# A change to a kernel

A Trainium2 kernel in raw Bass. Each change is traced through the code before it is run; then its result is given, and at the end why.

## The inputs

From the reference program:

~~~python
D_MODEL = 1024
BATCH = 1
SEQ = 256
DEPTH = 1
FOURIER_GROUPS = 4
FOURIER_CH = 128
FOURIER_WIDTH = FOURIER_GROUPS * FOURIER_CH
HEAD_DIM = 64
N_Q_HEADS = 8
N_KV_HEADS = 2
GQA_GROUP = N_Q_HEADS // N_KV_HEADS
ATTN_WIDTH = N_Q_HEADS * HEAD_DIM
KV_WIDTH = N_KV_HEADS * HEAD_DIM
MIX_WIDTH = FOURIER_WIDTH + ATTN_WIDTH
IN_WIDTH = FOURIER_WIDTH + ATTN_WIDTH + 2 * KV_WIDTH
WINDOW = 128
Q_BLOCK = 128
N_BUCKETS = 32
MAX_DISTANCE = 128
N_EXPERTS = 32
TOP_K = 4
D_EXPERT = D_MODEL
SWIGLU_ALPHA = 1.702
SWIGLU_LIMIT = 7.0
EXPERT_BLOCK = 256
NORM_EPS = 1e-5
QK_EPS = 1e-6
kernel_name = "hybrid_fnet_swa_moe_encoder"
_drawn_inputs = setup_inputs
def setup_inputs(seed: int = 0) -> dict:
    key = jax.random.key(seed)
    ks = jax.random.split(key, 20)
    f32 = jnp.float32
    nrm = lambda k, shape, scale: jax.random.normal(k, shape, f32) * scale
    return {
        "x": nrm(ks[0], (BATCH, SEQ, D_MODEL), 1.0),
        "norm1": 1.0 + nrm(ks[1], (DEPTH, D_MODEL), 0.02),
        "w_in": nrm(ks[2], (DEPTH, D_MODEL, IN_WIDTH), D_MODEL ** -0.5),
        "q_norm": 1.0 + nrm(ks[3], (DEPTH, HEAD_DIM), 0.02),
        "k_norm": 1.0 + nrm(ks[4], (DEPTH, HEAD_DIM), 0.02),
        "sinks": nrm(ks[5], (DEPTH, N_Q_HEADS), 0.5),
        "rel_bias": nrm(ks[6], (N_BUCKETS, N_Q_HEADS), 0.3),
        "w_fourier": nrm(ks[7], (DEPTH, FOURIER_GROUPS, FOURIER_CH, FOURIER_CH), FOURIER_CH ** -0.5),
        "g_fourier_out": 1.0 + nrm(ks[8], (DEPTH, FOURIER_WIDTH), 0.02),
        "g_attn_out": 1.0 + nrm(ks[9], (DEPTH, ATTN_WIDTH), 0.02),
        "w_out": nrm(ks[10], (DEPTH, MIX_WIDTH, D_MODEL), MIX_WIDTH ** -0.5),
        "norm2": 1.0 + nrm(ks[11], (DEPTH, D_MODEL), 0.02),
        "w_router": nrm(ks[12], (DEPTH, D_MODEL, N_EXPERTS), D_MODEL ** -0.5),
        "b_router": nrm(ks[13], (DEPTH, N_EXPERTS), 0.01),
        "w_gate_up": nrm(ks[14], (DEPTH, N_EXPERTS, D_MODEL, 2 * D_EXPERT), D_MODEL ** -0.5),
        "b_gate_up": nrm(ks[15], (DEPTH, N_EXPERTS, 2 * D_EXPERT), 0.01),
        "w_down": nrm(ks[16], (DEPTH, N_EXPERTS, D_EXPERT, D_MODEL), D_EXPERT ** -0.5),
        "b_down": nrm(ks[17], (DEPTH, N_EXPERTS, D_MODEL), 0.01),
    }
def setup_inputs(seed=0):
    import zlib
    import numpy as np
    out = dict(_drawn_inputs(seed))
    spreads = {}
    factors = {'k_norm': 2.71, 'sinks': 8.0, 'b_gate_up': 8.0, 'b_down': 8.0}
    for name, (base, spread) in spreads.items():
        noise = np.random.default_rng([zlib.crc32(name.encode()), seed]).standard_normal(out[name].shape)
        drawn = base * np.exp(spread * noise) if base else spread * noise
        out[name] = __import__('jax').numpy.asarray(drawn.astype(out[name].dtype))
    for name, factor in factors.items():
        out[name] = (out[name] * factor).astype(out[name].dtype)
    return out
~~~

## The kernel

This version passes the check below. Parts that the changes do not touch are left out, as marked.

~~~python
from contextlib import ExitStack
import concourse.bass as bass
import numpy as np
from concourse import mybir
F32 = mybir.dt.float32
F32R = mybir.dt.float32r
I32 = mybir.dt.int32
ALU = mybir.AluOpType
ACT = mybir.ActivationFunctionType
AX_X = mybir.AxisListType.X
P = 128
SEQ, D = 256, 1024
NT = SEQ // P
KD = D // P
G, FC = 4, 128
FW = G * FC
HD, HQ, HKV = 64, 8, 2
AW, KVW = HQ * HD, HKV * HD
QKV = AW + 2 * KVW
INW = FW + QKV
NB, MAXD, WINDOW = 32, 128, 128
E, TOPK, DE = 32, 4, 1024
SLOTS = 64
PASSES = SEQ // SLOTS
NORM_EPS, QK_EPS = 1e-5, 1e-6
LIMIT, ALPHA = 7.0, 1.702
MASKED = -1e30
TILE = 512
GU_TILES, DN_TILES = 2 * DE // TILE, D // TILE
TILES = GU_TILES + DN_TILES
HALF_K = KD // 2
HALVES = 2 * TILES
# ... lines 33 to 39 stand in the diff
EXT = TOEP + P
CONST = {}
_at = 0
for _name, _n in (("ident", P), ("iota", 2 * SLOTS), ("fold", SLOTS), ("cos_pos", NT * SEQ), ("msin_pos", NT * SEQ), ("cos_ch", FC), ("sin_ch", FC),
                  ("flip", P), ("before", P), ("ones", P), ("bucket", EXT)):
    CONST[_name] = (_at, _at + _n)
    _at += _n
NCONST = _at
def constants():
# ... lines 49 to 52 left out
    put("ident", np.eye(P))
    pos, ch = np.arange(SEQ), np.arange(FC)
    ang = 2 * np.pi * ((pos[:, None] * pos[None]) % SEQ) / SEQ
    rows = lambda a: a.reshape(NT, P, SEQ).transpose(1, 0, 2).reshape(P, NT * SEQ)
    put("cos_pos", rows(np.cos(ang)))
    put("msin_pos", rows(-np.sin(ang)))
    angc = 2 * np.pi * ((ch[:, None] * ch[None]) % FC) / FC
    ortho = 1.0 / np.sqrt(SEQ * FC)
    put("cos_ch", np.cos(angc) * ortho)
    put("sin_ch", np.sin(angc) * ortho)
    put("flip", np.eye(P)[::-1])
    put("before", np.triu(np.ones((P, P)), 1))
    put("ones", np.ones((P, P)))
    half, exact = NB // 2, NB // 4
    m = np.zeros((NB + 1, EXT))
    for i in range(EXT):
        rel = i - (EXT // 2 - 1)
        n = abs(rel)
        if n > WINDOW:
            m[NB, i] = 1
# ... lines 73 to 79 left out
    put("fold", np.concatenate([np.eye(SLOTS)] * 2))
    return c
def hybrid_layer(nc, x, norm1, w_in, q_norm, k_norm, sinks, rel_bias, w_fourier, g_fourier_out, g_attn_out,
                 w_out, norm2, w_router, b_router, w_gate_up, b_gate_up, w_down, b_down, consts, bias_rows, out):
    base = -(-nc.sbuf_base // 64) * 64
    KB = 1024
    def sb(name, shape, dt, at):
# ... lines 87 to 93 stand in the diff
    w_out_sb = sb("w_out_sb", [KD, D], F32, 96)
    q_t = sb("q_t", [HQ // 2, SEQ], F32, 128)
    b_down_sb = sb("b_down_sb", [D], F32, 153.25)
    k_t = sb("k_t", [SEQ], F32, 132)
    u_t = sb("u_t", [G, SEQ], F32, 133)
    ch_w = sb("ch_w", [G, 2, FC], F32, 137)
    w_f_sb = sb("w_f_sb", [G, FC], F32, 141)
    route = sb("route", [11, NT, E], F32, 141)
    x_sb = sb("x_sb", [NT, D], F32, 144)
    const = sb("const", [NCONST], F32, 152)
    ae = sb("ae", [KD, 2 * SLOTS], F32R, 157.75)
    b_gu = sb("b_gu", [2, E * KD], F32, 162)
# ... lines 106 to 112 stand in the diff
    x_t = sb("x_t", [KD, SEQ], F32, 168)
    pq = sb("pq", [NT, 2, FW], F32, 168)
    toep = sb("toep", [HQ, TOEP], F32, 176)
    mix_t = sb("mix_t", [KD, SEQ], F32, 168)
    norm2_sb = sb("norm2_sb", [D], F32, 184)
    xe = sb("xe", [KD, 2 * SLOTS], F32R, 184)
    z_sb = sb("z_sb", [NT, QKV], F32, 188)
    h2 = sb("h2", [NT, D], F32, 188)
# ... lines 121 to 125 left out
    y_mix = sb("y_mix", [NT, D], F32, 194)
    h2_t = sb("h2_t", [KD, SEQ], F32, 196)
# ... lines 128 to 131 left out
    squares = sb("squares", [NT * (AW + KVW)], F32, 202)
    ext_sb = sb("ext_sb", [EXT], F32, 202)
    w_router_sb = sb("w_router_sb", [KD, E], F32, 205.5)
    scatter = sb("scatter", [SEQ], F32, 203.5)
# ... lines 136 to 138 left out
    rel_sb = sb("rel_sb", [HQ], F32, 206.5)
    counts = sb("counts", [2, NT, 16 + E], F32, 206.625)
    gates_t = sb("gates_t", [SEQ], F32, 202)
    scrap = sb("scrap", [D], F32, 188)
    def c(name, rows=P):
        lo, hi = CONST[name]
        return const[0:rows, lo:hi]
    ident = c("ident")
# ... lines 147 to 153 stand in the diff
    ssqk = cells(NT * (HQ + HKV))
# ... lines 155 to 161 stand in the diff
    bank = [nc.alloc_psum_tensor(f"bank{i}", [P, 512], F32) for i in range(8)]
    acc = lambda t, h: bank[4 + 2 * t + h]
    sem = nc.alloc_semaphore
    ident_in = sem("ident_in")
    x_in, const_in, rows_in, misc_in, bgu_in, wf_in = (sem(n) for n in ("x_in", "const_in", "rows_in", "misc_in", "bgu_in", "wf_in"))
    win_in = [sem(f"win_in{i}") for i in range(4)]
    wout_in, bias_out, toep_in, late_in = (sem(n) for n in ("wout_in", "bias_out", "toep_in", "late_in"))
    raw_in = [sem(f"raw_in{i}") for i in range(HALVES)]
    y_out = sem("y_out")
    names = """pe_small zu_ps dve_small dve_step xt_ps xt_sb z_ps zu_sb z_sb_done cw_ps cw_sb qk_ready qkt_ps qkt_sb
        pq_ps pq_sb sq_done ss_ready rstd_ready score_ps score_sb max_done exp_done four_ps yf_sb pt_ps pt_sb
        pv_ps pv_sb ya_sb mixt_ps mixt_sb bgu_ps bgu_sb proj_ps x2_done x2_sq h2_ready h2t_ps h2t_sb logit_ps
        expl_in expl_out sel_ready rank_ps gates_ready picks_ready gt_ps gt_sb bdown_ps h2h_done h2l_done
        trips_ready consts_made rinv_ready""".split()
    s = {n: sem("s_" + n) for n in names}
    high_split, low_split, half_used = sem("high_split"), sem("low_split"), sem("half_used")
    tile_copied, rows_ps, rows_copied = sem("tile_copied"), sem("rows_ps"), sem("rows_copied")
    fold_ps, fold_read, gate_ready, sig_ready, act_ready = (sem(n) for n in ("fold_ps", "fold_read", "gate_ready", "sig_ready", "act_ready"))
    gates_by_token = sem("gates_by_token")
    hot_ready, scat_ps, scat_sb, pool_step, moe_step, scattered, pool_turn = (sem(n) for n in ("hot_ready", "scat_ps", "scat_sb", "pool_step", "moe_step", "scattered", "pool_turn"))
    final_sb = sem("final_sb")
# ... lines 183 to 189 left out
    def load_half(sp, e, what, tile, part, slot):
        src = w_gu_v if what == "gu" else w_dn_v
        src = src[bass.ds(e, 1)].rearrange("a p k n -> (a p) k n")[:, HALF_K * part:HALF_K * (part + 1), TILE * tile:TILE * (tile + 1)]
        sp.dma_start(raw[slot][:, :].rearrange("p (k n) -> p k n", n=TILE), src).then_inc(raw_in[slot], 16)
    def load_trips(eng):
        eng.wait_ge(s["trips_ready"], 1)
        return eng.value_load(trips[0:1, 1:2], min_val=E - 1, max_val=E * PASSES - 1)
    block = nc.Block()
    block.__enter__()
# ... lines 199 to 219 stand in the diff
        sp.wait_ge(s["dve_small"], 2)
        sp.dma_start(bias_rows, ext_sb[0:HQ, :]).then_inc(bias_out, 16)
        def first(a, b):
            for q in range(a, b):
                if q < FIRST:
                    load_half(sp, 0, "gu", q // 2, q % 2, q)
                else:
                    what, tile = ORDER[(q - FIRST) // 2]
                    load_half(sp, 1, what, tile, q % 2, q)
        sp.wait_ge(bias_out, 16)
        shifted = bass.AP(tensor=bias_rows.tensor, offset=bias_rows.offset, ap=[[1, P], [EXT, HQ], [1, TOEP]])
        sp.dma_start(toep[:, :, :], shifted).then_inc(toep_in, 16)
        first(0, WIN_SLOT)
        sp.dma_start(w_out_sb[:, :, :], w_out[0].rearrange("(k p) n -> p k n", p=P)).then_inc(wout_in, 16)
        sp.wait_ge(s["zu_ps"], 1)
        first(WIN_SLOT, P_SLOT)
        sp.wait_ge(s["four_ps"], NT)
        sp.dma_start(b_down_sb[0:E, :], b_down[0]).then_inc(late_in, 16)
        sp.dma_start(w_router_sb[:, :, :], w_router[0].rearrange("(k p) n -> p k n", p=P)).then_inc(late_in, 16)
        sp.wait_ge(s["score_sb"], 8)
        sp.dma_start(norm2_sb[:, :], norm2.broadcast_to([P, D])).then_inc(late_in, 16)
        sp.wait_ge(s["pv_ps"], 2)
        first(P_SLOT, HALVES)
        def stream(i, a=0):
            for r in range(a, HALVES):
                what, tile = ORDER[r // 2]
                sp.wait_ge(half_used, i * HALVES + (FIRST + r + 1))
                load_half(sp, (i + (2 if what == "gu" else 1)) % E, what, tile, r % 2, place(r)[0])
        stream(-1, AHEAD)
        with sp.Fori(0, E - 2) as i:
            stream(i)
        sp.wait_ge(s["trips_ready"], 1)
        next_to_last = sp.value_load(trips[0:1, 2:3], min_val=E - 2, max_val=E * PASSES - 2)
        with sp.If(next_to_last > E - 2):
            with sp.Fori(E - 2, next_to_last) as i:
                stream(i)
        for r in range(2 * DN_TILES):
            sp.wait_ge(half_used, next_to_last * HALVES + (FIRST + r + 1))
            load_half(sp, E - 1, "dn", r // 2, r % 2, place(r)[0])
        for t in range(NT):
            for h in range(2):
                sp.wait_ge(final_sb, 2 * t + h + 1)
                sp.dma_start(out[0, t * P:(t + 1) * P, h * 512:(h + 1) * 512], x_sb[:, t, h * 512:(h + 1) * 512]).then_inc(y_out, 16)
        sp.wait_ge(y_out, 16 * 2 * NT)
    @block.gpsimd
    def _(pool):
        step = [0]
        def rsqrt(dst, src, n):
            nc.gpsimd.tensor_tensor(dst, src, half_neg[:, 0:n], ALU.pow).then_inc(s["rstd_ready"], 1)
# ... lines 269 to 274 left out
        rsqrt(rqk, ssqk, NT * (HQ + HKV))
        for n, (dst, src) in enumerate(((rstdf, ssf), (rstda, ssa), (rstd2, ss2))):
            for t in range(NT):
                pool.wait_ge(s["ss_ready"], 3 + 2 * n + t)
                rsqrt(dst[:, t:t + 1], src[:, t:t + 1], 1)
        step[0] = 1
# ... lines 281 to 290 left out
        def gates(j, steps):
            pick(1, j, steps)
            for t in range(NT):
                last = nc.gpsimd.tensor_scalar(hot_gate[:, t, :], iota, pick_now[:, 1, t:t + 1], pick_now[:, 1, NT + t:NT + t + 1],
                                               ALU.is_equal, ALU.mult)
# ... lines 296 to 306 left out
            gates(i + 1, i * 2 + 6)
    @block.scalar
    def _(a):
        def copy(dst, src, **k):
            return nc.scalar.activation(dst, src, ACT.Copy, **k)
        def split(slot, fills, n, fresh=False):
            a.wait_ge(raw_in[slot], fills * 16)
# ... lines 314 to 319 stand in the diff
            a.wait_ge(s["sq_done"], t + 1)
        for i in range(2):
            a.wait_ge(s["cw_ps"], i + 1)
            copy(ch_w[:, :, i, :], bank[i][:, :].rearrange("p (g n) -> p g n", g=G)).then_inc(s["cw_sb"], 1)
        a.wait_ge(bias_out, 16)
        for t in range(NT):
            a.wait_ge(s["z_sb_done"], 2 * (t + 1))
            nc.scalar.activation(squares[:, t * (AW + KVW):(t + 1) * (AW + KVW)], z_sb[:, t, 0:AW + KVW], ACT.Square).then_inc(s["sq_done"], 1)
        a.wait_ge(s["zu_ps"], 1)
        for g in range(2):
            copy(u_t[:, 2 * g:2 * g + 2, :], bank[2 + g][:, :].rearrange("p (g n) -> p g n", g=2)).then_inc(s["zu_sb"], 1)
        a.wait_ge(s["rstd_ready"], 1)
        for t in range(NT):
            for b in range(2):
                a.wait_ge(s["pq_ps"], t + 1)
                copy(pq[:, t, :, 2 * b * FC:(2 * b + 2) * FC].rearrange("p m (g d) -> p g m d", g=2),
                     bank[2 * t + b][:, :].rearrange("p (g m d) -> p g m d", g=2, m=2), scale=rstd1[:, t:t + 1]).then_inc(s["pq_sb"], 1)
        def squares_of(src, dst):
# ... lines 338 to 351 stand in the diff
        a.wait_ge(s["four_ps"], 2)
# ... lines 353 to 359 stand in the diff
        squares_of(y_mix[:, 0, FW:D], ssa[:, 0:1])
        for t in range(NT):
            a.wait_ge(s["mixt_ps"], t + 1)
# ... lines 363 to 390 stand in the diff
            split(n, 1, n, True)
        a.wait_ge(s["expl_in"], 1)
        nc.scalar.activation(route[:, 8], route[:, 7], ACT.Exp).then_inc(s["expl_out"], 1)
        def rows(j, part):
            a.wait_ge(rows_ps, j * 2 + (part + 1))
            copy(xe[:, :, part * SLOTS:(part + 1) * SLOTS], bank[2 + part][:, :].rearrange("p (k n) -> p k n", k=KD)).then_inc(rows_copied, 1)
        def gate_up(t, halves, n):
            a.wait_ge(half_used, halves)
            copy(gu_sb[:, n % 2, :], bank[t % 2][:, :]).then_inc(tile_copied, 1)
        def sigmoid(n):
            a.wait_ge(gate_ready, n)
            nc.scalar.activation(half_sig[:, :], gate_c[:, :], ACT.Tanh, scale=ALPHA / 2).then_inc(sig_ready, 1)
# ... lines 403 to 421 left out
        def iteration(i, last):
# ... lines 423 to 425 left out
            def down(tile, m):
                a.wait_ge(half_used, number(i, 2 * tile + 2))
                copy(y_sb[:, m, :], bank[tile % 2][:, :]).then_inc(tile_copied, 1)
            def scatter_rows():
                a.wait_ge(scat_ps, i + 1)
                copy(scatter[:, :], bank[3][:, 0:SEQ]).then_inc(scat_sb, 1)
# ... lines 432 to 465 left out
    def _(v):
        n_step = [0]
        def step(ins):
            n_step[0] += 1
            ins.then_inc(s["dve_step"], 1)
            v.wait_ge(s["dve_step"], n_step[0])
        nc.vector.memset(rel_sb[NB:NB + 1, :], MASKED).then_inc(s["dve_small"], 1)
        v.wait_ge(s["pe_small"], 1)
        step(nc.vector.tensor_copy(cols[:, :], bank[2][:, 0:18]))
        def mean_eps(ssum, n, eps, *waits):
            nc.vector.tensor_scalar(ssum, ssum, 1.0 / n, eps, ALU.mult, ALU.add).then_inc(s["ss_ready"], 1)
# ... lines 477 to 483 stand in the diff
                v.wait_ge(s["sq_done"], NT)
                mean_eps(ss1, D, NORM_EPS)
        v.wait_ge(s["z_ps"], 1)
        v.wait_ge(s["rstd_ready"], 1)
        for t in range(NT):
            nc.vector.tensor_scalar(z_sb[:, t, 0:AW].rearrange("p (c i d) -> p i c d", i=HKV, d=HD),
                                    bank[4 + 2 * t][:, :].rearrange("p (i c d) -> p i c d", i=HKV, d=HD),
                                    rstd1[:, t:t + 1], None, ALU.mult).then_inc(s["z_sb_done"], 1)
            nc.vector.tensor_scalar(z_sb[:, t, AW:QKV], bank[5 + 2 * t][:, 0:2 * KVW], rstd1[:, t:t + 1], None, ALU.mult).then_inc(s["z_sb_done"], 1)
        NH = HQ + HKV
        for t in range(NT):
            v.wait_ge(s["sq_done"], NT + 1 + t)
            step(nc.vector.tensor_reduce(ssqk[:, t * NH:(t + 1) * NH],
                                         squares[:, t * NH * HD:(t + 1) * NH * HD].rearrange("p (h d) -> p h d", d=HD), AX_X, ALU.add))
        mean_eps(ssqk, HD, QK_EPS)
        v.wait_ge(s["rstd_ready"], 2)
        for t in range(NT):
            qk = z_sb[:, t, 0:AW + KVW].rearrange("p (h d) -> p h d", d=HD)
            nc.vector.tensor_tensor(qk, qk, rqk[:, t * NH:(t + 1) * NH].unsqueeze(2).broadcast_to([P, NH, HD]), ALU.mult).then_inc(s["qk_ready"], 1)
        for t in range(NT):
            v.wait_ge(s["qkt_ps"], t + 1)
            nc.vector.tensor_scalar(q_t[:, :, t * P:(t + 1) * P], bank[4 + 2 * t][:, :].rearrange("p (c n) -> p c n", n=P),
                                    cols[:, 16:17], None, ALU.mult).then_inc(s["qkt_sb"], 1)
# ... lines 507 to 544 stand in the diff
        for t in range(NT):
            v.wait_ge(s["rstd_ready"], 3 + t)
# ... lines 547 to 553 stand in the diff
        for t in range(NT):
            v.wait_ge(s["proj_ps"], t + 1)
            for h in range(2):
                xs = x_sb[:, t, h * 512:(h + 1) * 512]
                nc.vector.tensor_tensor(xs, bank[4 + 2 * t + h][:, :], xs, ALU.add).then_inc(s["x2_done"], 1)
            v.wait_ge(s["sq_done"], 9 + t)
            mean_eps(ss2[:, t:t + 1], D, NORM_EPS)
            v.wait_ge(late_in, 16 * 3)
            v.wait_ge(s["rstd_ready"], 7 + t)
            nc.vector.scalar_tensor_tensor(out=h2[:, t, :], in0=x_sb[:, t, :], scalar=rstd2[:, t:t + 1], in1=norm2_sb[:, :],
                                           op0=ALU.mult, op1=ALU.mult).then_inc(s["h2_ready"], 1)
        for t in range(NT):
            v.wait_ge(s["h2h_done"], t + 1)
            nc.vector.tensor_tensor(h2_low[:, t, :], h2[:, t, :], h2_high[:, t, :].bitcast(F32), ALU.subtract).then_inc(s["h2l_done"], 1)
        lg, gt, eq, sel, excl, tmp, cond, dl, ex, gate, key = (route[:, i] for i in range(11))
        pad = [counts[:, 0], counts[:, 1]]
        v.wait_ge(s["logit_ps"], 1)
        for t in range(NT):
            ins = nc.vector.tensor_tensor(lg[:, t, :], bank[4 + 2 * t][:, 0:E], b_router_sb, ALU.add)
        step(ins)
        for t in range(NT):
            ins = nc.vector.max(top8[:, t, :], lg[:, t, :])
        step(ins)
        fourth = top8[:, :, TOPK - 1:TOPK].broadcast_to([P, NT, E])
        first = top8[:, :, 0:1].broadcast_to([P, NT, E])
        nc.vector.tensor_tensor(dl, lg, first, ALU.subtract).then_inc(s["expl_in"], 1)
        nc.vector.tensor_tensor(gt, lg, fourth, ALU.is_gt)
        step(nc.vector.tensor_tensor(eq, lg, fourth, ALU.is_equal))
        nc.vector.tensor_reduce(over[:, 0:NT], gt, AX_X, ALU.add)
        nc.vector.memset(counts[:, :, :, 0:16], 0.0)
        step(nc.vector.tensor_copy(pad[0][:, :, 16:48], eq))
        nc.vector.tensor_scalar(over[:, 0:NT], over[:, 0:NT], -1.0, float(TOPK), ALU.mult, ALU.add)
        for n in range(5):
            src, dst = pad[n % 2], pad[(n + 1) % 2]
            step(nc.vector.tensor_tensor(dst[:, :, 16:48], src[:, :, 16:48], src[:, :, 16 - 2 ** n:48 - 2 ** n], ALU.add))
        step(nc.vector.tensor_tensor(excl, pad[1][:, :, 16:48], eq, ALU.subtract))
        step(nc.vector.tensor_tensor(cond, excl, over[:, 0:NT].unsqueeze(2).broadcast_to([P, NT, E]), ALU.is_lt))
        step(nc.vector.tensor_tensor(tmp, cond, eq, ALU.mult))
        nc.vector.tensor_tensor(sel, gt, tmp, ALU.add).then_inc(s["sel_ready"], 1)
        v.wait_ge(s["sel_ready"], 1)
        v.wait_ge(s["expl_out"], 1)
        step(nc.vector.tensor_tensor(ex, ex, sel, ALU.mult))
        step(nc.vector.tensor_reduce(over[:, NT:2 * NT], ex, AX_X, ALU.add))
        step(nc.vector.reciprocal(over[:, NT:2 * NT], over[:, NT:2 * NT]))
        nc.vector.tensor_tensor(gate, ex, over[:, NT:2 * NT].unsqueeze(2).broadcast_to([P, NT, E]), ALU.mult).then_inc(s["gates_ready"], 1)
        v.wait_ge(s["rank_ps"], 1)
        step(nc.vector.scalar_tensor_tensor(out=key, in0=bank[5][:, 0:NT * E].rearrange("p (t e) -> p t e", e=E), scalar=1.0,
                                            in1=sel, op0=ALU.add, op1=ALU.mult))
        v.wait_ge(s["consts_made"], 1)
        v.wait_ge(s["gates_ready"], 1)
        for b in range(PASSES):
            for t in range(NT):
                nc.vector.tensor_scalar(picks[:, b * E:(b + 1) * E, t], key[:, t, :], -1.0 - SLOTS * b, None, ALU.add)
# ... lines 607 to 618 left out
        nc.vector.tensor_copy(gates_t[0:E, :], bank[7][0:E, 0:SEQ]).then_inc(s["gt_sb"], 1)
        def split(slot, n):
            v.wait_ge(high_split, n + 1)
            nc.vector.tensor_tensor(low[slot][:, :], raw[slot][:, :], high[slot % HIGH_RING][:, :].bitcast(F32), ALU.subtract).then_inc(low_split, 1)
        def inputs(e, a, n):
            v.wait_ge(fold_ps, n + 1)
            T = bank[2][:, :].rearrange("p (j c s) -> p j c s", j=2, c=4)
            bias = b_gu[:, :, bass.ds(e * KD + 4 * a, 4)].unsqueeze(3).broadcast_to([P, 2, 4, SLOTS])
            nc.vector.tensor_tensor(guf[:, :].rearrange("p (j c s) -> p j c s", j=2, c=4), T, bias, ALU.add).then_inc(fold_read, 1)
# ... lines 628 to 632 left out
            nc.vector.scalar_tensor_tensor(out=prod[:, :], in0=up_c[:, :], scalar=1.0, in1=gate_c[:, :],
                                           op0=ALU.add, op1=ALU.mult).then_inc(moe_step, 1)
        def outputs(a, n):
            v.wait_ge(sig_ready, n + 1)
            v.wait_ge(moe_step, 4 * n + 2)
            nc.vector.scalar_tensor_tensor(out=act[:, :], in0=half_sig[:, :], scalar=1.0, in1=prod[:, :],
                                           op0=ALU.add, op1=ALU.mult).then_inc(moe_step, 1)
# ... lines 640 to 645 left out
            nc.vector.tensor_tensor(lo, a4, hi.bitcast(F32), ALU.subtract).then_inc(act_ready, 1)
# ... lines 647 to 657 left out
        with v.Fori(0, last_trip) as i:
            for r in range(AHEAD, AHEAD + HALVES):
                split(place(r)[0], number(i, r))
                if r == 8:
                    inputs((i + 1) % E, 0, i * PAIRS + PAIRS)
# ... lines 663 to 665 left out
                if r == 14:
                    inputs((i + 1) % E, 1, i * PAIRS + (PAIRS + 1))
            outputs(1, i * PAIRS + (PAIRS + 1))
        for t in range(NT):
            for h in range(2):
                v.wait_ge(scattered, 1)
                xs = x_sb[:, t, h * 512:(h + 1) * 512]
                nc.vector.tensor_tensor(xs, acc(t, h)[:, :], xs, ALU.add).then_inc(final_sb, 1)
    @block.tensor
    def _(pe):
        mm, tr = nc.tensor.matmul, nc.tensor.transpose
        pe.wait_ge(ident_in, 16)
        pe.wait_ge(rows_in, 16 * 7)
        tr(bank[2][:, 0:18], rows_sb[0:18, :], c("ident", 18)[:, 0:18]).then_inc(s["pe_small"], 1)
        def x_chunk(k):
            if k >= 2:
                pe.wait_ge(s["xt_sb"], k - 1)
            for t in range(NT):
                ins = tr(bank[k % 2][:, t * P:(t + 1) * P], x_sb[:, t, k * P:(k + 1) * P], ident)
            ins.then_inc(s["xt_ps"], 1)
        def qk_transposes():
            for t in range(NT):
                pe.wait_ge(s["qk_ready"], t + 1)
                pe.wait_ge(s["z_sb_done"], 2 * NT)
# ... lines 690 to 708 stand in the diff
                mm(bank[3][0:HQ, :], rel_sb[0:NB + 1, :], c("bucket", NB + 1), start=True, stop=True).then_inc(s["pe_small"], 1)
        ins.then_inc(s["z_ps"], 1)
        pe.wait_ge(wf_in, 16)
        pe.wait_ge(s["xt_sb"], KD)
        for i, name in enumerate(("cos_ch", "sin_ch")):
            mm(bank[i][:, :], c(name), w_f_sb[:, :, :].rearrange("p g d -> p (g d)"), start=True, stop=True).then_inc(s["cw_ps"], 1)
        pe.wait_ge(s["dve_small"], 2)
        for k in range(KD):
# ... lines 717 to 724 stand in the diff
            for g in range(G):
# ... lines 726 to 740 stand in the diff
                if qb == 0 and g == 0:
                    pe.wait_ge(s["bgu_sb"], 1)
                if qb == 1 and g == 0:
                    pe.wait_ge(s["mixt_sb"], NT)
                if g >= 2:
# ... lines 746 to 752 stand in the diff
            for h in range(HQ):
                if h % 2 == 0:
                    pe.wait_ge(s["pt_sb"], 4 * qb + h // 2 + 1)
                for k in range(NT):
                    v0 = AW + KVW + (h // (HQ // HKV)) * HD
                    mm(bank[qb][:, h * HD:(h + 1) * HD], probs_t[:, h, k, :], z_sb[:, k, v0:v0 + HD],
                       start=k == 0, stop=k == NT - 1)
# ... lines 760 to 768 stand in the diff
            for m, name in enumerate(("cos_pos", "msin_pos")):
                table = c(name).rearrange("p (s n) -> p s n", s=NT)
                for st in range(NT):
                    ins = mm(bank[t][:, :], table[:, st, t * P:(t + 1) * P], pq[:, st, m, :], start=n == 0, stop=n == 2 * NT - 1)
                    n += 1
            ins.then_inc(s["four_ps"], 1)
        pe.wait_ge(bgu_in, 16)
        for j in range(2):
            for t in range(2):
# ... lines 778 to 784 stand in the diff
            for k in range(G):
                ins = tr(bank[b][:, k * P:(k + 1) * P], y_mix[:, t, lo + k * P:lo + (k + 1) * P], ident)
            ins.then_inc(s["mixt_ps"], 1)
        def project(t, ks, start, stop):
            for k in ks:
                for h in range(2):
                    ins = mm(bank[4 + 2 * t + h][:, :], mix_t[:, k, t * P:(t + 1) * P], w_out_sb[:, k, h * 512:(h + 1) * 512],
                             start=start and k == ks[0], stop=stop and k == ks[-1])
            return ins
        pe.wait_ge(s["yf_sb"], NT)
        pe.wait_ge(s["pt_sb"], 4)
        for t in range(NT):
# ... lines 797 to 828 stand in the diff
        mm(bank[5][:, E:2 * E], c("ones"), sel[:, 0, :], start=True, stop=False)
        mm(bank[5][:, E:2 * E], c("before"), sel[:, 1, :], start=False, stop=True)
        mm(bank[5][:, 2 * E:3 * E], c("ones"), sel[:, 0, :], start=True, stop=False)
        mm(bank[5][:, 2 * E:3 * E], c("ones"), sel[:, 1, :], start=False, stop=True).then_inc(s["rank_ps"], 1)
        pe.wait_ge(s["gates_ready"], 1)
        for t in range(NT):
            ins = tr(bank[7][0:E, t * P:(t + 1) * P], route[:, 9, t, :], ident)
        ins.then_inc(s["gt_ps"], 1)
        def output_biases():
            pe.wait_ge(s["gt_sb"], 1)
            pe.wait_ge(s["trips_ready"], 1)
            for t in range(NT):
                for h in range(2):
                    ins = mm(acc(t, h)[:, :], gates_t[0:E, t * P:(t + 1) * P], b_down_sb[0:E, h * 512:(h + 1) * 512],
                             start=True, stop=False, skip_group_check=True)
            ins.then_inc(s["bdown_ps"], 1)
        def pick(j, part):
            pe.wait_ge(hot_ready, j + 1)
            for k in range(KD):
                for t in range(NT):
                    ins = mm(bank[2 + part][:, k * SLOTS:(k + 1) * SLOTS], (h2_high, h2_low)[part][:, t, k * P:(k + 1) * P], hot[:, t, :],
                             start=t == 0, stop=t == NT - 1)
            ins.then_inc(rows_ps, 1)
        def tile(n, first, slots, rows):
            m = 0
            b = bank[(n if isinstance(n, int) else first[2]) % 2]
            for part in range(2):
                if rows is not xe_rows:
                    pe.wait_ge(act_ready, first[1] + (part + 1))
                for ready, half in ((high_split, high[slots[part] % HIGH_RING]), (low_split, low[slots[part]])):
                    pe.wait_ge(ready, first[0] + (part + 1))
                    for kk in range(HALF_K):
                        ins = mm(b[:, :], rows(HALF_K * part + kk), half[:, kk * TILE:(kk + 1) * TILE],
                                 start=m == 0, stop=m == 2 * KD - 1)
                        m += 1
                ins.then_inc(half_used, 1)
        def fold(n, copied):
# ... lines 866 to 868 left out
            for a in range(2):
                src = gu_sb[:, a, :].rearrange("p (c f j) -> p j c f", c=2, j=2)
                for j in range(2):
                    for ch in range(2):
                        at = (4 * j + 2 * a + ch) * SLOTS
                        ins = mm(bank[2][:, at:at + SLOTS], src[:, j, ch], c("fold"), start=True, stop=True)
# ... lines 875 to 958 left out
~~~

## The check

Each version is built for the chip and then run in the instruction-level simulator with its race detector on. The run must end, and the outputs must be finite and agree with the reference within bounds. A version can fail by a data race, a semaphore race, a deadlock, NaN or inf, wrong values, a read of memory that it has not written, or a refusal by the build. The simulator fills memory that was never written with NaN and refuses most reads of bytes that still belong to an earlier tile.

## Change 1, to the kernel above

~~~diff
--- before.py
+++ after.py
@@ -33,7 +33,7 @@
 HALF = HALF_K * TILE
 HIGH_RING = 6
 PAIRS = GU_TILES // 2
-WIN_SLOT, P_SLOT, PT_SLOT = 7, 10, 11
+WIN_SLOT, P_SLOT, PT_SLOT = 7, 9, 11
 FIRST = 2 * GU_TILES
 AHEAD = 4
 TOEP = 3 * P
@@ -87,7 +87,7 @@
         return nc.alloc_sbuf_tensor_at(name, [P, *shape], dt, offset=base + int(at * KB))
     raw = [sb(f"raw{q}", [HALF], F32, 8 * q) for q in range(HALVES)]
     w_in_sb = sb("w_in_sb", [KD, INW], F32, 8 * WIN_SLOT)
-    probs = sb("probs", [HQ, SEQ], F32, 8 * P_SLOT)
+    probs = sb("probs", [NT, HQ, SEQ], F32, 8 * P_SLOT)
     probs_t = sb("probs_t", [HQ, NT, P], F32, 8 * PT_SLOT)
     low = [sb(f"low{q}", [HALF], F32R, 8 * q) for q in range(HALVES)]
     high = [sb(f"high{q}", [HALF], F32R, 96 + 8 * q) for q in range(HIGH_RING)]
@@ -106,7 +106,7 @@
     picks = sb("picks", [E * PASSES + 1, 2 * NT], F32, 164)
     rows_sb = sb("rows_sb", [P], F32, 166.125)
     cols = sb("cols", [18], F32, 166.625)
-    small = sb("small", [224], F32, 166.75)
+    small = sb("small", [280], F32, 166.75)
     trips = sb("trips", [4], I32, 167.875)
     h2_high = sb("h2_high", [NT, D], F32R, 168)
     h2_low = sb("h2_low", [NT, D], F32R, 176)
@@ -147,7 +147,7 @@
     _n = [0]
     def cells(n):
         _n[0] += n
-        assert _n[0] <= 224
+        assert _n[0] <= 280
         return small[:, _n[0] - n:_n[0]]
     ss1, rstd1, ssf, rstdf = cells(NT), cells(NT), cells(NT), cells(NT)
     ssa, rstda, ss2, rstd2 = cells(NT), cells(NT), cells(NT), cells(NT)
@@ -155,7 +155,7 @@
     rqk = cells(NT * (HQ + HKV))
     half_neg = cells(NT * (HQ + HKV))
     sink_sb, b_router_sb = cells(HQ), cells(E)
-    mx, nmx, sink_d, esink, rsum, rinv, rinv_q = (cells(HQ) for _ in range(7))
+    mx, nmx, sink_d, esink, rsum, rinv, rinv_q = ([cells(HQ) for _ in range(NT)] for _ in range(7))
     over = cells(4)
     top8 = cells(NT * 8).rearrange("p (t n) -> p t n", n=8)
     n_max = cells(4)
@@ -199,21 +199,13 @@
     @block.sync
     def _(sp):
         sp.dma_start(ident, consts[:, 0:P]).then_inc(ident_in, 16)
-        for at, n, v in ((0, KD, norm1), (KD, G, g_fourier_out), (KD + G, AW // P, g_attn_out)):
-            sp.dma_start(rows_sb[at:at + n, :], v.rearrange("l (a p) -> (l a) p", p=P)).then_inc(rows_in, 16)
-        for at, v in ((16, q_norm), (17, k_norm)):
-            for i in range(2):
-                sp.dma_start(rows_sb[at:at + 1, i * HD:(i + 1) * HD], v).then_inc(rows_in, 16)
         for t in range(NT):
             sp.dma_start(x_sb[:, t, :], x[0, t * P:(t + 1) * P, :]).then_inc(x_in, 16)
-        sp.dma_start(rel_sb[0:NB, :], rel_bias).then_inc(misc_in, 16)
         w_in_v = w_in[0].rearrange("(k p) n -> p k n", p=P)
-        for i in range(4):
-            sp.dma_start(w_in_sb[:, 2 * i:2 * i + 2, :], w_in_v[:, 2 * i:2 * i + 2, :]).then_inc(win_in[i], 16)
-            if i == 0:
+        for k in range(KD):
+            sp.dma_start(w_in_sb[:, k, :], w_in_v[:, k, :]).then_inc(win_in[k // 2], 16)
+            if k == 3:
                 sp.dma_start(const[:, P:NCONST], consts[:, P:NCONST]).then_inc(const_in, 16)
-                sp.dma_start(sink_sb, sinks.broadcast_to([P, HQ])).then_inc(misc_in, 16)
-                sp.dma_start(b_router_sb, b_router.broadcast_to([P, E])).then_inc(misc_in, 16)
         sp.dma_start(w_f_sb[:, :, :], w_fourier[0].rearrange("g c d -> c g d")).then_inc(wf_in, 16)
         sp.dma_start(b_gu_rows[:, :, :], b_gate_up[0].rearrange("e (k n) -> (e k) n", k=KD)
                      .rearrange("(t r) n -> r t n", r=P)).then_inc(bgu_in, 16)
@@ -314,6 +306,14 @@
             if not fresh:
                 a.wait_ge(half_used, n - (HIGH_RING - 1))
             copy(high[slot % HIGH_RING][:, :], raw[slot][:, :]).then_inc(high_split, 1)
+        for at, n, src in ((0, KD, norm1), (KD, G, g_fourier_out), (KD + G, AW // P, g_attn_out)):
+            a.dma_start(rows_sb[at:at + n, :], src.rearrange("l (a p) -> (l a) p", p=P)).then_inc(rows_in, 16)
+        for at, src in ((16, q_norm), (17, k_norm)):
+            for i in range(2):
+                a.dma_start(rows_sb[at:at + 1, i * HD:(i + 1) * HD], src).then_inc(rows_in, 16)
+        a.dma_start(rel_sb[0:NB, :], rel_bias).then_inc(misc_in, 16)
+        a.dma_start(sink_sb, sinks.broadcast_to([P, HQ])).then_inc(misc_in, 16)
+        a.dma_start(b_router_sb, b_router.broadcast_to([P, E])).then_inc(misc_in, 16)
         a.wait_ge(x_in, 16 * NT)
         for t in range(NT):
             nc.scalar.activation(scrap[:, :], x_sb[:, t, :], ACT.Square, accum_out=ss1[:, t:t + 1]).then_inc(s["sq_done"], 1)
@@ -338,14 +338,16 @@
             nc.scalar.activation(squares[:, 0:src.shape[-1]], src, ACT.Square, accum_out=dst).then_inc(s["sq_done"], 1)
         def exps(qb):
             a.wait_ge(s["max_done"], qb + 1)
-            nc.scalar.activation(esink, sink_d, ACT.Exp)
+            nc.scalar.activation(esink[qb], sink_d[qb], ACT.Exp)
             for h in range(HQ):
-                nc.scalar.activation(probs[:, h, :], probs[:, h, :], ACT.Exp, bias=nmx[:, h:h + 1],
-                                     accum_out=rsum[:, h:h + 1]).then_inc(s["exp_done"], 1)
+                nc.scalar.activation(probs[:, qb, h, :], probs[:, qb, h, :], ACT.Exp, bias=nmx[qb][:, h:h + 1],
+                                     accum_out=rsum[qb][:, h:h + 1]).then_inc(s["exp_done"], 1)
         def transposed_probs(qb):
             for g in range(4):
                 a.wait_ge(s["pt_ps"], 4 * qb + g + 1)
                 copy(probs_t[:, 2 * g:2 * g + 2, :, :], bank[2 + g % 2][:, :].rearrange("p (h k n) -> p h k n", h=2, k=NT)).then_inc(s["pt_sb"], 1)
+        exps(0)
+        exps(1)
         a.wait_ge(s["four_ps"], 1)
         squares_of(bank[0][:, :], ssf[:, 0:1])
         a.wait_ge(s["sq_done"], 5)
@@ -353,7 +355,6 @@
         squares_of(bank[1][:, :], ssf[:, 1:2])
         a.wait_ge(s["bgu_ps"], 1)
         copy(b_gu[:, :, :], bank[2][:, :].rearrange("p (j n) -> p j n", j=2)).then_inc(s["bgu_sb"], 1)
-        exps(0)
         transposed_probs(0)
         a.wait_ge(s["pv_sb"], 1)
         a.wait_ge(s["sq_done"], 6)
@@ -363,28 +364,31 @@
             for k in range(G):
                 ins = copy(mix_t[:, k, t * P:(t + 1) * P], bank[2 + t][:, k * P:(k + 1) * P], scale=cols[:, KD + k:KD + k + 1])
             ins.then_inc(s["mixt_sb"], 1)
-        exps(1)
         transposed_probs(1)
         a.wait_ge(s["mixt_ps"], 3)
         for k in range(G):
-            ins = copy(mix_t[:, G + k, 0:P], bank[3][:, k * P:(k + 1) * P], scale=cols[:, KD + G + k:KD + G + k + 1])
+            ins = copy(mix_t[:, G + k, 0:P], bank[0][:, k * P:(k + 1) * P], scale=cols[:, KD + G + k:KD + G + k + 1])
         ins.then_inc(s["mixt_sb"], 1)
         a.wait_ge(s["pv_sb"], 2)
         a.wait_ge(s["sq_done"], 7)
         squares_of(y_mix[:, 1, FW:D], ssa[:, 1:2])
+        def second_norm(t, scrap):
+            a.wait_ge(s["x2_done"], 2 * (t + 1))
+            a.wait_ge(s["sq_done"], 8 + t)
+            nc.scalar.activation(scrap, x_sb[:, t, :], ACT.Square, accum_out=ss2[:, t:t + 1]).then_inc(s["sq_done"], 1)
+        def normed(t):
+            a.wait_ge(s["sq_done"], 9 + t)
+            for b in range(2):
+                a.wait_ge(s["h2t_ps"], 2 * t + b + 1)
+                copy(h2_t[:, 4 * b:4 * b + 4, t * P:(t + 1) * P], bank[2 * t + b][:, :].rearrange("p (k n) -> p k n", k=4)).then_inc(s["h2t_sb"], 1)
+        second_norm(0, y_mix[:, 0, :])
         a.wait_ge(s["mixt_ps"], 4)
         for k in range(G):
             ins = copy(mix_t[:, G + k, P:SEQ], bank[2][:, k * P:(k + 1) * P], scale=cols[:, KD + G + k:KD + G + k + 1])
         ins.then_inc(s["mixt_sb"], 1)
-        for t in range(NT):
-            a.wait_ge(s["x2_done"], 2 * (t + 1))
-            a.wait_ge(s["sq_done"], 8 + t)
-            nc.scalar.activation(y_mix[:, t, :], x_sb[:, t, :], ACT.Square, accum_out=ss2[:, t:t + 1]).then_inc(s["sq_done"], 1)
-        a.wait_ge(s["sq_done"], 10)
-        for t in range(NT):
-            for b in range(2):
-                a.wait_ge(s["h2t_ps"], 2 * t + b + 1)
-                copy(h2_t[:, 4 * b:4 * b + 4, t * P:(t + 1) * P], bank[(2 - 2 * t) + b][:, :].rearrange("p (k n) -> p k n", k=4)).then_inc(s["h2t_sb"], 1)
+        normed(0)
+        second_norm(1, mix_t[:, 0:4, :].rearrange("p k n -> p (k n)"))
+        normed(1)
         for t in range(NT):
             copy(h2_high[:, t, :], h2[:, t, :]).then_inc(s["h2h_done"], 1)
         for n in range(2):
@@ -477,7 +481,7 @@
         for k in range(KD):
             v.wait_ge(s["xt_ps"], k + 1)
             nc.vector.tensor_scalar(x_t[:, k, :], bank[k % 2][:, 0:SEQ], cols[:, k:k + 1], None, ALU.mult).then_inc(s["xt_sb"], 1)
-            if k == 2:
+            if k == 6:
                 v.wait_ge(s["pe_small"], 2)
                 nc.vector.tensor_copy(ext_sb[0:HQ, :], bank[3][0:HQ, :]).then_inc(s["dve_small"], 1)
             if k == 3:
@@ -507,38 +511,37 @@
             nc.vector.tensor_scalar(k_t[:, t * P:(t + 1) * P], bank[5 + 2 * t][:, 0:P], cols[:, 17:18], None, ALU.mult).then_inc(s["qkt_sb"], 1)
         def scores(qb):
             off = P * (1 - qb)
-            if qb:
-                v.wait_ge(s["pt_ps"], 4)
             for g, h in enumerate((0, 4, 2, 6)):
                 v.wait_ge(s["score_ps"], qb + 1)
                 if qb == 0 and g == 0:
                     v.wait_ge(toep_in, 16)
-                nc.vector.scalar_tensor_tensor(out=probs[:, h:h + 2, :], in0=bank[4 + g][:, :].rearrange("p (h n) -> p h n", h=2),
+                nc.vector.scalar_tensor_tensor(out=probs[:, qb, h:h + 2, :], in0=bank[4 + g][:, :].rearrange("p (h n) -> p h n", h=2),
                                                scalar=HD ** -0.5, in1=toep[:, h:h + 2, off:off + SEQ],
                                                op0=ALU.mult, op1=ALU.add).then_inc(s["score_sb"], 1)
             for g, h in enumerate((0, 4, 2, 6)):
                 v.wait_ge(s["score_sb"], 4 * qb + g + 1)
-                ins = nc.vector.tensor_reduce(mx[:, h:h + 2], probs[:, h:h + 2, :], AX_X, ALU.max)
+                ins = nc.vector.tensor_reduce(mx[qb][:, h:h + 2], probs[:, qb, h:h + 2, :], AX_X, ALU.max)
             step(ins)
             v.wait_ge(misc_in, 16 * 3)
-            step(nc.vector.tensor_tensor(mx, mx, sink_sb, ALU.max))
-            nc.vector.tensor_scalar(nmx, mx, -1.0, None, ALU.mult)
-            nc.vector.tensor_tensor(sink_d, sink_sb, mx, ALU.subtract).then_inc(s["max_done"], 1)
+            step(nc.vector.tensor_tensor(mx[qb], mx[qb], sink_sb, ALU.max))
+            nc.vector.tensor_scalar(nmx[qb], mx[qb], -1.0, None, ALU.mult)
+            nc.vector.tensor_tensor(sink_d[qb], sink_sb, mx[qb], ALU.subtract).then_inc(s["max_done"], 1)
         def attended(qb):
             v.wait_ge(s["exp_done"], HQ * (qb + 1))
-            step(nc.vector.tensor_tensor(rsum, rsum, esink, ALU.add))
-            nc.vector.reciprocal(rinv, rsum).then_inc(s["rinv_ready"], 1)
+            step(nc.vector.tensor_tensor(rsum[qb], rsum[qb], esink[qb], ALU.add))
+            nc.vector.reciprocal(rinv[qb], rsum[qb]).then_inc(s["rinv_ready"], 1)
             v.wait_ge(s["pv_ps"], qb + 1)
-            step(nc.vector.tensor_copy(rinv_q, bank[1 - qb][:, 0:HQ]))
+            step(nc.vector.tensor_copy(rinv_q[qb], bank[1 - qb][:, 0:HQ]))
             nc.vector.tensor_tensor(y_mix[:, qb, FW:D].rearrange("p (h d) -> p h d", d=HD),
                                     bank[qb][:, :].rearrange("p (h d) -> p h d", d=HD),
-                                    rinv_q.unsqueeze(2).broadcast_to([P, HQ, HD]), ALU.mult).then_inc(s["pv_sb"], 1)
+                                    rinv_q[qb].unsqueeze(2).broadcast_to([P, HQ, HD]), ALU.mult).then_inc(s["pv_sb"], 1)
         def attention_norm(qb):
             v.wait_ge(s["sq_done"], 7 + qb)
             mean_eps(ssa[:, qb:qb + 1], AW, NORM_EPS)
             v.wait_ge(s["rstd_ready"], 5 + qb)
             nc.vector.tensor_scalar(y_mix[:, qb, FW:D], y_mix[:, qb, FW:D], rstda[:, qb:qb + 1], None, ALU.mult).then_inc(s["ya_sb"], 1)
         scores(0)
+        scores(1)
         for t in range(NT):
             v.wait_ge(s["sq_done"], 5 + t)
             mean_eps(ssf[:, t:t + 1], FW, NORM_EPS)
@@ -547,7 +550,6 @@
             v.wait_ge(s["bgu_ps"], 1)
             nc.vector.tensor_scalar(y_mix[:, t, 0:FW], bank[t][:, :], rstdf[:, t:t + 1], None, ALU.mult).then_inc(s["yf_sb"], 1)
         attended(0)
-        scores(1)
         attention_norm(0)
         attended(1)
         attention_norm(1)
@@ -690,19 +692,28 @@
                 for ch in range(HQ // 2):
                     tr(bank[4 + 2 * t][:, ch * P:(ch + 1) * P], z_sb[:, t, ch * P:(ch + 1) * P], c("flip"))
                 tr(bank[5 + 2 * t][:, 0:P], z_sb[:, t, AW:AW + KVW], ident).then_inc(s["qkt_ps"], 1)
+        def scores(qb):
+            pe.wait_ge(s["qkt_sb"], 2 * NT)
+            if qb:
+                pe.wait_ge(s["score_sb"], 4)
+            for ch in range(HQ // 2):
+                for i in range(HKV):
+                    ins = mm(bank[4 + 2 * (ch // 2) + i][:, (ch % 2) * SEQ:(ch % 2 + 1) * SEQ],
+                             q_t[i * HD:(i + 1) * HD, ch, qb * P:(qb + 1) * P], k_t[i * HD:(i + 1) * HD, :], start=True, stop=True)
+            ins.then_inc(s["score_ps"], 1)
         pe.wait_ge(x_in, 16 * NT)
         x_chunk(0)
         for k in range(KD):
             if k + 1 < KD:
                 x_chunk(k + 1)
-            pe.wait_ge(win_in[k // 2], 16)
+            pe.wait_ge(win_in[k // 2], 16 * (1 + k % 2))
             pe.wait_ge(s["xt_sb"], k + 1)
             first, last = k == 0, k == KD - 1
             for t in range(NT):
                 xt = x_t[:, k, t * P:(t + 1) * P]
                 mm(bank[4 + 2 * t][:, :], xt, w_in_sb[:, k, FW:FW + AW], start=first, stop=last)
                 ins = mm(bank[5 + 2 * t][:, 0:2 * KVW], xt, w_in_sb[:, k, FW + AW:INW], start=first, stop=last)
-            if k == 0:
+            if k == 4:
                 pe.wait_ge(misc_in, 16 * 3)
                 pe.wait_ge(const_in, 16)
                 pe.wait_ge(s["dve_small"], 1)
@@ -717,8 +728,10 @@
             for g in range(G):
                 ins = mm(bank[2 + g // 2][:, (g % 2) * SEQ:(g % 2 + 1) * SEQ], w_in_sb[:, k, g * FC:(g + 1) * FC], x_t[:, k, :],
                          start=k == 0 and g % 2 == 0, stop=k == KD - 1, skip_group_check=True)
+            if k == 5:
+                qk_transposes()
         ins.then_inc(s["zu_ps"], 1)
-        qk_transposes()
+        scores(0)
         pe.wait_ge(s["zu_sb"], 2)
         pe.wait_ge(s["cw_sb"], 2)
         for t in range(NT):
@@ -726,15 +739,6 @@
                 ins = mm(bank[2 * t + g // 2][:, (g % 2) * 2 * FC:(g % 2 + 1) * 2 * FC], u_t[:, g, t * P:(t + 1) * P],
                          ch_w[:, g, :, :].rearrange("p m d -> p (m d)"), start=True, stop=True)
             ins.then_inc(s["pq_ps"], 1)
-        def scores(qb):
-            pe.wait_ge(s["qkt_sb"], 2 * NT)
-            if qb:
-                pe.wait_ge(s["score_sb"], 4)
-            for ch in range(HQ // 2):
-                for i in range(HKV):
-                    ins = mm(bank[4 + 2 * (ch // 2) + i][:, (ch % 2) * SEQ:(ch % 2 + 1) * SEQ],
-                             q_t[i * HD:(i + 1) * HD, ch, qb * P:(qb + 1) * P], k_t[i * HD:(i + 1) * HD, :], start=True, stop=True)
-            ins.then_inc(s["score_ps"], 1)
         def transposed_probs(qb):
             for g in range(4):
                 pe.wait_ge(s["exp_done"], HQ * qb + 2 * g + 2)
@@ -746,7 +750,7 @@
                     pe.wait_ge(s["pt_sb"], 4 * qb + g - 1)
                 for h in range(2):
                     for k in range(NT):
-                        ins = tr(bank[2 + g % 2][:, (h * NT + k) * P:(h * NT + k + 1) * P], probs[:, 2 * g + h, k * P:(k + 1) * P], c("flip"))
+                        ins = tr(bank[2 + g % 2][:, (h * NT + k) * P:(h * NT + k + 1) * P], probs[:, qb, 2 * g + h, k * P:(k + 1) * P], c("flip"))
                 ins.then_inc(s["pt_ps"], 1)
         def attend(qb):
             pe.wait_ge(s["yf_sb"], qb + 1)
@@ -760,9 +764,10 @@
             pe.wait_ge(s["yf_sb"], NT)
             if qb:
                 pe.wait_ge(s["pv_sb"], 1)
+                pe.wait_ge(s["mixt_sb"], 3)
             pe.wait_ge(s["rinv_ready"], qb + 1)
-            mm(bank[1 - qb][:, 0:HQ], c("flip"), rinv, start=True, stop=True).then_inc(s["pv_ps"], 1)
-        scores(0)
+            mm(bank[1 - qb][:, 0:HQ], c("flip"), rinv[qb], start=True, stop=True).then_inc(s["pv_ps"], 1)
+        scores(1)
         pe.wait_ge(s["pq_sb"], 2 * NT)
         for t in range(NT):
             n = 0
@@ -778,7 +783,6 @@
                 ins = tr(bank[2][:, (2 * j + t) * P:(2 * j + t + 1) * P],
                          b_gu_rows[:, t, :].rearrange("p (n j) -> p j n", j=2)[:, j], ident)
         ins.then_inc(s["bgu_ps"], 1)
-        scores(1)
         transposed_probs(0)
         attend(0)
         def mix_transpose(b, t, lo):
@@ -797,32 +801,36 @@
             mix_transpose(2 + t, t, 0)
         pe.wait_ge(s["score_sb"], 8)
         pe.wait_ge(wout_in, 16)
-        for t in range(NT):
-            pe.wait_ge(s["mixt_sb"], t + 1)
-            project(t, range(G), True, False)
+        pe.wait_ge(s["mixt_sb"], 1)
+        project(0, range(G), True, False)
         transposed_probs(1)
+        pe.wait_ge(s["ya_sb"], 1)
+        mix_transpose(0, 0, FW)
         attend(1)
-        pe.wait_ge(s["ya_sb"], 1)
-        mix_transpose(3, 0, FW)
-        pe.wait_ge(s["mixt_sb"], 3)
         project(0, range(G, KD), False, True).then_inc(s["proj_ps"], 1)
+        project(1, range(G), True, False)
         pe.wait_ge(s["ya_sb"], 2)
         pe.wait_ge(s["pt_sb"], 8)
         mix_transpose(2, 1, FW)
-        pe.wait_ge(s["mixt_sb"], 4)
-        project(1, range(G, KD), False, True).then_inc(s["proj_ps"], 1)
-        for t in range(NT):
+        def normed_transpose(t):
             pe.wait_ge(s["h2_ready"], t + 1)
             for b in range(2):
                 for k in range(4):
-                    ins = tr(bank[(2 - 2 * t) + b][:, k * P:(k + 1) * P], h2[:, t, (4 * b + k) * P:(4 * b + k + 1) * P], ident)
+                    ins = tr(bank[2 * t + b][:, k * P:(k + 1) * P], h2[:, t, (4 * b + k) * P:(4 * b + k + 1) * P], ident)
                 ins.then_inc(s["h2t_ps"], 1)
-        pe.wait_ge(late_in, 16 * 3)
-        for t in range(NT):
+        def router(t):
             pe.wait_ge(s["h2t_sb"], 2 * (t + 1))
             for k in range(KD):
                 ins = mm(bank[4 + 2 * t][:, 0:E], h2_t[:, k, t * P:(t + 1) * P], w_router_sb[:, k, :], start=k == 0, stop=k == KD - 1)
-        ins.then_inc(s["logit_ps"], 1)
+            return ins
+        pe.wait_ge(s["pv_sb"], 2)
+        normed_transpose(0)
+        pe.wait_ge(s["mixt_sb"], 4)
+        project(1, range(G, KD), False, True).then_inc(s["proj_ps"], 1)
+        pe.wait_ge(late_in, 16 * 3)
+        router(0)
+        normed_transpose(1)
+        router(1).then_inc(s["logit_ps"], 1)
         sel = route[:, 3]
         pe.wait_ge(s["sel_ready"], 1)
         mm(bank[5][:, 0:E], c("before"), sel[:, 0, :], start=True, stop=True)
~~~

### Trace

**1. Hunks in order.**
- `P_SLOT` 10→9. `probs` gains a leading `NT`. `small` grows from 224 to 280 cells, and seven softmax statistics become per-block lists.
- The seven `rows_sb` loads, `rel_sb`, `sink_sb` and `b_router_sb` move from SP to the scalar queue. `w_in_sb` loads become eight, on four semaphores, two each. The const load follows k=3.
- ACT: `exps(0)` and `exps(1)` run early, the third mix copy reads bank 0, the second norm splits by t, one scrap becomes `mix_t`, and `h2_t` sources become `bank[2*t+b]`.
- DVE: the `ext_sb` copy moves to k=6, `scores(1)` runs early, and the `pt_ps` wait goes.
- PE: odd `win_in` waits become 32. The bucket matmul moves to k=4, `qk_transposes` to k=5, and `scores` earlier. Mix, attend, project, norm and router are reordered.

**2. Does the space fit?** `probs` is 2·8·256·4 = 16 KiB at 72, ending at 88, where `probs_t` starts. `small` is 1120 bytes at 166.75, ending at 167.84375, below `trips` at 167.875. Cells: 16 + 60 + 40 + 112 + 4 + 16 + 4 = 252, within 280. Both fit.

**3. Do the aliases of `probs` hold?** `w_in_sb` covers 56 to 96. The first `probs` write waits `score_ps` ≥ 1, incremented by PE after the last zu matmul, so w_in reads are over. Raw slots 7 and 8 (56 to 72) load after `zu_ps`. Slots 9 to 11 load after `pv_ps` ≥ 2, behind every transpose of `probs` and read of `probs_t`. Closed.

**4. Moved small loads.** `rows_in` totals 3+4 = 7 and PE waits 16·7. `misc_in` totals 3 and its waits are 16·3. Every wait names the total, so completion order among those DMAs does not matter. Row NB of `rel_sb` is the DVE memset's own partition.

**5. The w_in loads.** SP issues, with no wait between them:
`sp.dma_start(w_in_sb[:, k, :], w_in_v[:, k, :]).then_inc(win_in[k // 2], 16)`
PE waits `pe.wait_ge(win_in[k // 2], 16 * (1 + k % 2))`.
- k=0: `win_in[0]` ≥ 16. Chunks 0 and 1 are both in flight, each adding up to 16 in single steps, one per SDMA engine.
- k=1: `win_in[0]` ≥ 32, the full total, which is sound.
- k=4: `win_in[2]` ≥ 16, with chunks 4 and 5 contributing. k=6 is alike, and k=7 waits for the total again.

Can the 16 come from a mixture? The source and destination have 128 partitions, so sixteen engines finish independently. Twelve increments from chunk 0 and four from chunk 1 give 16 while part of chunk 0 is missing. The Trainium skill, on why a DMA increments by 16, warns of two DMAs in flight sharing one semaphore and tells of stale partitions read that way. It also says completion is not FIFO per issuing engine, so the single SP queue does not help.

Does another wait cover chunk 0? Before its first z matmul PE has waited `ident_in`, `rows_in`, `x_in`, `xt_sb` and this wait; none concerns `w_in_sb`. The old code put one DMA on each `win_in`, so 16 was the total. This wait is open: different increments can meet it, for k = 0, 2, 4 and 6.

**6. Does the early chain deadlock?** PE at k=4 waits misc, const and `dve_small` ≥ 1, all issued unconditionally. DVE at k=6 waits `xt_ps` ≥ 7, made by PE at k=5, and `pe_small` ≥ 2, made at k=4. PE's k=5 transposes come after the z loop, in the zu loop. They need `qk_ready`, which needs ACT's squares, `bias_out`, `dve_small` ≥ 2 and `rstd_ready` ≥ 2; none needs `zu_ps`. No cycle. `qk_transposes` writes banks 4 to 7 after `z_sb_done` ≥ 4, while the open zu groups lie in banks 2 and 3.

**7. Early scores and exps.** `scores(1)` on PE waits `score_sb` ≥ 4, so banks 4 to 7 have been read. DVE's second block writes `probs[:, 1]` and its own `mx[1]`, so the lost `pt_ps` wait guarded nothing that remains. ACT's `exps(1)` waits `max_done` ≥ 2, from DVE before it asks for `sq_done` 5. ACT has already made `pq_sb`, so PE proceeds.

**8. Bank 0 in the middle.** `mix_transpose(0, 0, FW)` waits `ya_sb` ≥ 1, later than DVE's read of bank 0 in `attended(0)`. `attend(1)` writes bank 1 after `pt_sb` ≥ 5, and ACT reached that only past `pv_sb` ≥ 1. Its reciprocal transpose into bank 0 waits `mixt_sb` ≥ 3, which ACT gives after `pt_ps` 8 and `mixt_ps` 3, both already issued by PE. `project(0, range(G, KD))` is covered by that same wait.

**9. Tail banks.** `normed_transpose(0)` uses banks 0 and 1 after `pv_sb` ≥ 2. `normed_transpose(1)` uses 2 and 3 after `mixt_sb` ≥ 4 and `pt_sb` ≥ 8. `router(0)` overwrites bank 4 after `h2_ready` 1, later than DVE's x2 read; `router(1)` is alike with bank 6. ACT runs `second_norm(0)`, the mix copy, `normed(0)`, `second_norm(1)`; `x2_done` 4 needs `proj_ps` 2, which needs only `mixt_sb` 4. No cycle.

**10. Tail SBUF.** `h2_t` (196 to 204) covers part of `y_mix` (194 to 202). ACT has waited `mixt_ps` ≥ 4, the last read of `y_mix[1]`, and `sq_done` ≥ 9 covers the scrap write into `y_mix[0]`. `h2[1]` (192 to 196) is written after `sq_done` ≥ 10. The scrap in `mix_t[:, 0:4, :]` is 1024 elements, written after `x2_done` ≥ 4, hence after all projection reads. `h2_high` follows `sq_done` ≥ 10.

**11. Weighing.** The reordering in banks and SBUF closes. What stays open is step 5: the wait of 16 on a semaphore fed by two concurrent DMAs. It is structural and is reached at PE's first projection matmul. It also implies an unordered read of `w_in_sb`, but the ambiguous wait itself comes first. The forecast is a semaphore race on `win_in`; the doubt is whether the detector treats two DMAs of one queue as ordered.

Verdict before the run: it fails with a semaphore race (chance of passing: 22 in 100).

### Result

The version failed with a semaphore race.

~~~text
SemaphoreRace: PE (I-1297) waits for semaphore $107 win_in0 >= 16, which can be met by SP (I-137) (incremented it to 16) and also by SP (I-138) (incremented it to 32): on hardware the wait may pass after either.
~~~

## Trying a fix

Step 5 found this: I-137 and I-138 are the loads of chunks 0 and 1 on `win_in0`, raising $107 to 16 and 32, and PE's I-1297 is the k=0 wait. Pairs 1 to 3 slip alike. Each chunk needs its own semaphore.

~~~diff
--- before.py
+++ after.py
@@ -165,5 +165,5 @@
     ident_in = sem("ident_in")
     x_in, const_in, rows_in, misc_in, bgu_in, wf_in = (sem(n) for n in ("x_in", "const_in", "rows_in", "misc_in", "bgu_in", "wf_in"))
-    win_in = [sem(f"win_in{i}") for i in range(4)]
+    win_in = [sem(f"win_in{i}") for i in range(KD)]
     wout_in, bias_out, toep_in, late_in = (sem(n) for n in ("wout_in", "bias_out", "toep_in", "late_in"))
     raw_in = [sem(f"raw_in{i}") for i in range(HALVES)]
@@ -204,5 +204,5 @@
         w_in_v = w_in[0].rearrange("(k p) n -> p k n", p=P)
         for k in range(KD):
-            sp.dma_start(w_in_sb[:, k, :], w_in_v[:, k, :]).then_inc(win_in[k // 2], 16)
+            sp.dma_start(w_in_sb[:, k, :], w_in_v[:, k, :]).then_inc(win_in[k], 16)
             if k == 3:
                 sp.dma_start(const[:, P:NCONST], consts[:, P:NCONST]).then_inc(const_in, 16)
@@ -707,5 +707,5 @@
             if k + 1 < KD:
                 x_chunk(k + 1)
-            pe.wait_ge(win_in[k // 2], 16 * (1 + k % 2))
+            pe.wait_ge(win_in[k], 16)
             pe.wait_ge(s["xt_sb"], k + 1)
             first, last = k == 0, k == KD - 1
~~~

Each of the eight semaphores now receives one DMA, so 16 is its total and means that the whole chunk has landed. The eight loads and per-chunk waits stay. Four more semaphores are needed; `win_in0` is number 107 and the printed allocations after it end near 201, so 256 likely suffices. The remaining risk is a second fault in the reordered attention or norm tail, whose printed bank and alias orderings close. Chance of passing: 85 in 100.

The patched version passed the check.

The run confirms the patched version in the simulator, which includes the reordered attention and norm tail; it was not run on a chip. The patch cures the fault: all eight loads and the per-chunk waits remain, nothing of the change is given up, and the four extra semaphores fit. The run tests the three hunks together, so it proves none of them alone. "Each chunk needs its own semaphore" is too strict: a wait for 32 at even k would also be sound, but it would wait for both chunks and give up the per-chunk wait.

## Why change 1 failed

The deciding rule is in the Trainium skill, on why a DMA increments by 16: each engine posts its own +1, so two DMAs in flight on one semaphore can fill each other's count. It also denies FIFO completion per issuing engine.

Before the change, one DMA of two chunks raised each `win_in[i]`, so 16 was the total.

On a chip, PE could read part of chunk 0 before it lands.

The trace in hindsight. Step 5 decided it. The message confirms k=0; k=2, 4 and 6 follow from the same code.

Step 9 is false in "`proj_ps` 2, which needs only `mixt_sb` 4". In PE's order it also stands behind `ya_sb` ≥ 2, `pt_sb` ≥ 8, `pv_sb` ≥ 2 and `h2_ready` ≥ 1. There is still no cycle, since `h2_ready` 1 rests on `second_norm(0)`, earlier on ACT. Step 8 also misnames the `rinv` matmul as a transpose: with `c("flip")` it reverses the partitions. The order argued there is unaffected.

The unordered read of `w_in_sb` in step 11 comes from the same fault, and the patched version removes it. That version's pass settles the early chain, banks and aliases for the simulator only. Step 2's 252 counts printed cells only.

To carry over. When several DMAs raise one semaphore, as after splitting a load, check every wait below the semaphore's total. Such a wait is safe when each increment that it does not count is ordered after the wait, or after the increments that it counts. Issue order on one queue does not by itself give either order.
